# A change to a kernel

A Trainium2 kernel in raw Bass. Each change is traced through the code before it is run; then its result is given, and at the end why.

## The inputs

From the reference program:

~~~python
D_MODEL = 1024
BATCH = 1
SEQ = 512
DEPTH = 1
HEAD_DIM = 64
ATT_WIDTH = D_MODEL // 2
RWKV_WIDTH = D_MODEL - ATT_WIDTH
ATT_HEADS = ATT_WIDTH // HEAD_DIM
RWKV_HEADS = RWKV_WIDTH // HEAD_DIM
MIX_WIDTH = ATT_WIDTH + RWKV_WIDTH
DILATED_PATTERNS = ((128, 1), (512, 4), (2048, 16))
DECAY_LORA = 64
AAA_LORA = 64
GATE_LORA = 128
SHIFT_WIDTH = 3 * RWKV_WIDTH + DECAY_LORA + AAA_LORA + GATE_LORA
IN_WIDTH = 3 * ATT_WIDTH + SHIFT_WIDTH
PEER_N_KEYS = 128
PEER_N_EXPERTS = PEER_N_KEYS * PEER_N_KEYS
PEER_HEADS = 8
PEER_KEY_DIM = 256
PEER_TOPK = 16
PEER_TOKEN_BLOCK = 128
NORM_EPS = 1e-6
LNX_EPS = 64e-5
MASK_VALUE = -1e30
RET_W = 3 * D_MODEL // 8
RET_HEADS = RET_W // HEAD_DIM
HGRN_W = 3 * D_MODEL // 8
HGRN_HEADS = HGRN_W // HEAD_DIM
HGRN_DK = HEAD_DIM
GLA_W = D_MODEL // 4
GLA_HEADS = GLA_W // HEAD_DIM
GLA_DK = HEAD_DIM // 2
GLA_QK = GLA_HEADS * GLA_DK
GLA_GATE_RANK = 16
GLA_TAU = 16.0
D_MIX = RET_W + HGRN_W + GLA_W
CHUNK = 64
ROPE_BASE = 10000.0
def setup_inputs(seed=0):
    out = dict(first_inputs(seed))
    for name, value in second_inputs(seed + 1).items():
        if name != "x":
            out[name + "_2"] = value
    return out
def setup_inputs(seed=0):
    import zlib
    import numpy as np
    out = dict(_drawn_inputs(seed))
    spreads = {}
    factors = {'norm1_g': 4.017,
     'q_norm_g': 8.0,
     'k_norm_g': 8.0,
     'w_decay_up': 6.894,
     'k_k': 3.93,
     'k_a': 3.237,
     'lnx_g': 8.0,
     'lnx_b': 8.0,
     'norm2_g': 8.0,
     'peer_w_query': 3.061,
     'peer_sub_keys1': 3.006,
     'peer_sub_keys2': 3.229,
     'peer_u': 3.38,
     'peer_v': 3.004,
     'norm_mix_2': 5.812,
     'norm_ffn_2': 6.405,
     'ret_norm_2': 8.0,
     'hgrn_norm_2': 8.0,
     'gla_ba_2': 8.0,
     'gla_norm_2': 8.0,
     'router_group_b_2': 8.0,
     'router_expert_b_2': 34.868,
     'norm_final_2': 8.861}
    for name, (base, spread) in spreads.items():
        noise = np.random.default_rng([zlib.crc32(name.encode()), seed]).standard_normal(out[name].shape)
        drawn = base * np.exp(spread * noise) if base else spread * noise
        out[name] = jnp.asarray(drawn.astype(out[name].dtype))
    for name, factor in factors.items():
        out[name] = (out[name] * factor).astype(out[name].dtype)
    return out
~~~

## The kernel

This version passes the check below. Parts that the changes do not touch are left out, as marked.

~~~python
from contextlib import ExitStack
import math
import numpy as np
import concourse.bass as bass
from concourse import mybir
ALU = mybir.AluOpType
ACT = mybir.ActivationFunctionType
AX = mybir.AxisListType
F32 = mybir.dt.float32
F32R = mybir.dt.float32r
I32 = mybir.dt.int32
U32 = mybir.dt.uint32
P = 128
S = 512
TT = S // P
D = 1024
KD = D // P
HD = 64
NEG_LOG_DECAY = math.exp(-0.5)
N_KEYS, PEER_HEADS, TOPK = 128, 8, 16
HK = PEER_HEADS * TOPK
N_EXPERTS, N_GROUPS, PER_GROUP, D_EXPERT = 32, 4, 8, 256
NR = N_GROUPS + N_EXPERTS
MOE_T = 64
MOE_EXTRA = 16
MOE_PAIRS = (N_EXPERTS + MOE_EXTRA) // 2
MOE_PLAIN = N_EXPERTS - MOE_EXTRA
# ... lines 28 to 45 left out
RC = 64
# ... lines 47 to 55 left out
    half = {m: ((r // (2 * m) == c // (2 * m)) & (r % (2 * m) < m) & (c % (2 * m) >= m)) for m in LEVELS}
# ... lines 57 to 73 left out
    bias = np.stack([logs - slope * masked for slope in slopes])
# ... lines 75 to 94 left out
    own = np.where(e < MOE_PLAIN, e, 2 * e - MOE_PLAIN) * MOE_T
    answer = 2 * (np.arange(TT)[None, :, None] * P + r[:, :, None]) + np.arange(2)[None, None, :] - NO_ROW
    row = lambda a: np.broadcast_to(a, (P, len(a)))
# ... lines 98 to 105 left out
        self.bank = [ctx.enter_context(nc.psum_tensor(f"bank{i}", [P, S], F32)) for i in range(8)]
# ... lines 107 to 110 left out
    def sems(self, ctx, *names):
        held = ExitStack()
        found = []
        for name in names:
            n = self.names[name] = self.names.get(name, 0) + 1
            found.append(held.enter_context(self.nc.semaphore(name if n == 1 else f"{name}_{n}")))
        ctx.callback(self.retire, found, held)
        return found if len(found) > 1 else found[0]
# ... lines 119 to 135 left out
        at = VEC_AT[name][0]
# ... lines 137 to 152 left out
        self.core, self.items, self.issued = core, items, 0
# ... lines 154 to 157 left out
    def view(self, i):
        n = self.items[i].shape[1]
        return self.slots[:, i % RING, 0:KD * n].rearrange("p (k n) -> p k n", k=KD)
# ... lines 161 to 169 left out
    def arrived(self, pe, i):
        pe.wait_ge(self.loaded[i % RING], 16 * (i // RING + 1))
def repeat(ap, n):
    return ap.unsqueeze(2).to_broadcast([ap.shape[0], ap.shape[1], n])
def tiled(ap, n):
    return ap.unsqueeze(1).to_broadcast([ap.shape[0], n, ap.shape[1]])
def allocate(core):
    nc = core.nc
    core.x = core.sb("x", [P, KD, S])
    core.vec = core.sb("vec", [P, NVEC])
    core.ident = core.sb("ident", [P, P])
    core.ones = core.sb("ones", [P, P])
    core.headones = core.sb("headones", [P, P])
    core.mod = core.sb("mod", [P, 12 * KD])
    core.gain = core.sb("gain", [P, 4 * KD])
    core.root = core.sb("root", [P, S])
    core.h_rows = nc.dram_tensor("h_rows_kept", (S, D), F32, kind="Internal").ap()
    core.x_kept = nc.dram_tensor("x_kept", (P, KD * S), F32, kind="Internal").ap()
    core.cond_kept = nc.dram_tensor("cond_kept", (1, D), F32, kind="Internal").ap()
    core.answered = nc.dram_tensor("answered", (2 * S, D), F32, kind="Internal").ap()
def tiles_of(core, first, plan):
    found = []
    for i, (kind, evac) in enumerate(plan):
# ... lines 193 to 201 left out
        self.core, self.at, self.conds = core, {}, [None, core.sb("cond_2", [P, D], ctx=st)[:, :]]
        self.dotted, self.added = core.sems(st, "mod_dotted", "mod_added")
# ... lines 204 to 210 left out
        to, loaded, _, other = self.at[n]
# ... lines 212 to 223 left out
        rows, loaded, count, _ = self.at[n]
        if f == 0:
            dve.wait_ge(loaded, count)
        row = rows[:, f * D:f * D + D]
# ... lines 228 to 230 left out
        core = self.core
        dve.wait_ge(self.dotted, hi)
        at = VEC_AT["ada_b"][0]
# ... lines 234 to 242 left out
class LaterModulation:
    FIRST, LAST, PLACES = 64, 96, 3
    AT = [14 + 13 * j // 8 for j in range(32)]
    def __init__(self, core, st):
        self.core, self.made = core, 0
        flat_x = core.x[:, :, :].rearrange("p k t -> p (k t)")
        self.x, self.rows, self.cond = flat_x, [flat_x[:, i * D:i * D + D] for i in range(self.PLACES)], flat_x[:, self.PLACES * D:(self.PLACES + 1) * D]
        self.kept, self.back, self.cond_loaded, self.dotted, self.added = core.sems(st, "x_kept", "x_back", "cond_loaded", "later_dotted", "later_added")
# ... lines 251 to 282 left out
        row = self.rows[j % self.PLACES]
# ... lines 284 to 287 left out
        core, lo, hi = self.core, self.FIRST, self.LAST
        at = VEC_AT["ada_b"][0]
# ... lines 290 to 294 left out
def stage_first(core, zr, qk, v, h, m, bias, bias_loaded):
    nc, ring, x, bank = core.nc, core.ring, core.x, core.bank
    PLAN = [("qk", 0, 4), ("qk", 4, 4), ("z", 12, 2), ("z", 0, 4), ("z", 4, 4), ("z", 8, 4), ("v", 0, 4)]
# ... lines 298 to 310 left out
    gain, shift, rms = core.gain[:, 0:8], core.mod[:, 0:8], core.root
# ... lines 312 to 314 left out
        own = core.sb("mod_rows", [P, 2, 2 * D], ctx=st)
# ... lines 316 to 325 left out
        in_loaded, c_loaded, c2_loaded, c_squashed, squared, summed, logged, inverted, scaled, shifted = core.sems(
            st, "in_loaded", "c_loaded", "c2_loaded", "c_squashed", "squared", "norm_summed", "logged", "inverted", "norm_scaled", "shifted")
        x_loaded, w_first = core.sems(st, "x_loaded0", "x_loaded1"), core.sems(st, "w_first0", "w_first1")
        r_upper, r_split, w_upper, w_split, chunk_used, bank_full = core.sems(
            st, "r_upper", "r_split", "w_upper", "w_split", "chunk_used", "bank_full")
# ... lines 331 to 563 left out
def stage_project(core, first, plan, rhs, only_dve=False, norm=None, root=None, router=None, ahead=None, later=None, rest=None):
    nc, ring = core.nc, core.ring
# ... lines 566 to 568 left out
    ROWS = 3
# ... lines 570 to 575 left out
        r_upper, r_split, w_upper, w_split, chunk_used, act_emptied, dve_emptied = core.sems(
            st, "r_upper", "r_split", "w_upper", "w_split", "chunk_used", "act_emptied", "dve_emptied")
        low_summed, high_summed = core.sems(st, "low_rows_summed", "high_rows_summed")
        bank_full, scaled, shifted, squared, summed, logged = core.sems(st, "bank_full", "norm_scaled", "shifted", "squared", "norm_summed", "logged")
# ... lines 580 to 753 left out
    def evac(eng, psum, f):
        d = dest(f)
        if eng.engine == mybir.EngineType.Activation:
            return eng.activation(d, psum, ACT.Copy)
        return eng.tensor_copy(d, psum)
# ... lines 759 to 764 left out
def stage_attention(core, qk, v, att, m, bias, bias_loaded):
    nc, bank = core.nc, core.bank
# ... lines 767 to 769 left out
    N, PAIR = len(UNITS), 2 * TT
# ... lines 771 to 776 left out
        scored, biased, topped, raised, turned, copied, mixed, inverse, scaled, out_turned, stored, cond_kept = core.sems(
            st, "scored", "biased", "topped", "raised", "turned", "copied", "att_mixed", "inverse", "scaled", "out_turned", "stored", "cond_kept")
# ... lines 779 to 899 left out
    for name, src in (("w_in", "w_in"), ("w_in2", "w_in_2"), ("w_out", "w_out"),
                      ("w_out2", "w_out_2"), ("w_query", "peer_w_query"), ("g_up", "g_up"), ("wa2", "gla_wa2_2")):
# ... lines 902 to 917 left out
        core = Core(nc, dram, ctx)
# ... lines 919 to 925 left out
        core.ring = WeightRing(core, [in1[i] for i in IN1_ORDER] + cuts(dram["w_out"], [512] * 2)
                               + cuts(dram["w_query"], [512] * 4) + [in2[i] for i in IN2_ORDER] + [None]
                               + cuts(dram["w_out2"], [512] * 2))
# ... lines 929 to 933 left out
def first_block(core, first, mixed):
    with ExitStack() as held:
        m = Modulation(core, held)
        with ExitStack() as st:
            zr = core.sb("zr", [P, 14, S], ctx=st)
            with ExitStack() as s2:
                qk = core.sb("qk", [P, KD, S], ctx=s2)
                v = core.sb("v", [P, TT, S], ctx=s2)
                bias, bias_loaded = attention_bias(core, s2)
# ... lines 943 to 947 left out
def stage_rwkv(core, zr, mixed, m):
    nc = core.nc
    R, K, V = 0, 4, 8
# ... lines 951 to 957 left out
def stage_rwkv_scan(core, zr, sig, a, kk, sel, restart, mixed, m):
    nc, bank = core.nc, core.bank
    R, K, V = 0, 4, 8
    ROUNDS, NC, NL = 8, S // RC, len(RLEVELS)
# ... lines 962 to 966 left out
    with ExitStack() as st:
# ... lines 968 to 973 left out
        work = core.sb("rwkv_work", [P, 21, S], ctx=st)
        lent = core.ring.slots[:, :, :].rearrange("p r (j t) -> p (r j) t", t=S)
        own = [work[:, i, :] for i in range(21)]
# ... lines 977 to 981 left out
        ahat, y0, u_sb, states, gain = own[14:19]
# ... lines 983 to 997 left out
        unit_bank = lambda u: bank[4 + u % 4]
# ... lines 999 to 1015 left out
        units = lambda ap: ap.rearrange("p (u t) -> p u t", t=RC)
# ... lines 1017 to 1041 left out
        with nc.Block() as block:
# ... lines 1043 to 1065 left out
            def _(dve):
# ... lines 1067 to 1111 left out
                def level(n, l, h):
# ... lines 1113 to 1118 left out
                    ps = compact(z_bank[h][:, 0:2 * RC], m).rearrange("p (i b) w -> p i b w", i=TT)
# ... lines 1120 to 1305 left out
            def _(act):
# ... lines 1307 to 1336 left out
                def raise_unit(u):
                    act.wait_ge(unit_full, u + 1)
                    act.activation(rates_of_unit(u), unit_bank(u)[:, :], ACT.Tanh, scale=0.5,
                                   bias=half_bias[:, u % 2, 4 * (u // 2 % 2) + u // 4:4 * (u // 2 % 2) + u // 4 + 1]).then_inc(unit_raised, 1)
# ... lines 1341 to 1414 left out
            def _(pe):
                def turn(n, j):
                    f = pair_of(n)
                    src = (zr[:, V + f, :], alpha, beta, kappa)[j]
# ... lines 1419 to 1584 left out
                def sum_squares(f, ps):
                    pe.wait_ge(squared, f + 1)
                    pe.matmul(ps[:, :], core.headones[:, :], rstd[f], start=True, stop=True).then_inc(sq_summed, 1)
                def side(i):
# ... lines 1589 to 1601 left out
                    ps = side_bank((what, f))
                    if what == "sum":
                        sum_squares(f, ps)
                    elif what == "bonus":
                        pe.wait_ge(weighed, f + 1)
                        pe.matmul(ps[:, :], core.headones[:, :], bonus[f], start=True, stop=True).then_inc(b_summed, 1)
                    else:
# ... lines 1609 to 1611 left out
                        pe.matmul(ps[:, :], g_up[:, f * P:f * P + P], gate_in, start=True, stop=True).then_inc(g_full, 1)
# ... lines 1613 to 1625 left out
def stage_residual(core, first, src, gate, router=None, later=None):
    x = core.x
    def evac(half):
        def f(eng, psum, t):
            k = 4 * half + t
# ... lines 1631 to 1637 stand in the diff
    def __init__(self, core, st, sc, idx, gates, scratch, iota):
        self.sc, self.idx, self.gates, self.iota = sc, idx, gates, iota
# ... lines 1640 to 1646 stand in the diff
        small = lambda i: scratch[:, 3, 2 * TOPK * i:2 * TOPK * (i + 1)].rearrange("p (a k) -> p a k", a=2)
        self.val, self.atf, self.partf, self.key = [small(i) for i in range(4)]
        self.best, self.expert, self.near = [scratch[:, 3, i * TOPK:(i + 1) * TOPK] for i in (8, 9, 10)]
        self.at = core.sb("topk_at", [P, 2, TOPK], U32, ctx=st)
        self.pos = core.sb("topk_pos", [P, TOPK], U32, ctx=st)
        self.part = core.sb("topk_part", [P, 2, TOPK], U32, ctx=st)
        self.den = core.sb("gate_den", [P, 1], ctx=st)
    def part_of_head(self, dve, g, part):
        t, h = divmod(g, PEER_HEADS)
        mine = slice(h * TOPK, h * TOPK + TOPK)
        def do(ins):
            self.steps += 1
            ins.then_inc(self.step, 1)
        def settled():
            dve.wait_ge(self.step, self.steps)
        def gated():
            settled()
            dve.sem_inc(self.gate, 1)
        def first_max(values, v):
            gated()
            for r in range(len(v)):
                do(dve.max(v[r][:, 0:8], values[r]))
        def without(values, v, others):
            gated()
            for r in range(len(v)):
                do(dve.match_replace(others[r], v[r][:, 0:8], values[r], self.LOWEST))
        def first_places(values, v, where):
            gated()
            for r in range(len(v)):
                do(dve.max_index(where[r][:, 0:8], v[r][:, 0:8], values[r]))
        def second_max(others, v):
            gated()
            for r in range(len(v)):
                do(dve.max(v[r][:, 8:16], others[r]))
        def second_places(others, v, where):
            gated()
# ... lines 1683 to 1700 stand in the diff
            second_places(two(self.rest), two(self.val), two(self.at))
        elif part == 6:
            settled()
            do(dve.tensor_tensor(self.cand.rearrange("p (a b) -> p a b", a=TOPK), self.val[:, 0, :].unsqueeze(2).to_broadcast(square),
                                 self.val[:, 1, :].unsqueeze(1).to_broadcast(square), ALU.add))
            do(dve.tensor_copy(self.atf, self.at[:, :, :]))
# ... lines 1707 to 1735 left out
        elif part == 15:
# ... lines 1737 to 1740 left out
            settled()
            dve.tensor_copy(self.idx[:, t, mine], self.expert).then_inc(self.head_ready, 1)
            dve.tensor_scalar(self.gates[:, t, mine], self.near, self.den[:, :], None, ALU.mult).then_inc(self.head_ready, 1)
    def raised(self, act, g):
        act.wait_ge(self.near_ready, g + 1)
        act.activation(self.near, self.near, ACT.Exp).then_inc(self.near_raised, 1)
# ... lines 1747 to 1753 stand in the diff
        units += [q3(tile), s3(tile - 1)]
    units += [s3(2 * PEER_HEADS - 1)] + [("turn", 1, g) for g in range(2)]
    return units, early
def stage_peer(core, first, mixed):
    nc, bank, x, ring = core.nc, core.bank, core.x, core.ring
    h2 = mixed
    DEPTH, AHEAD = 8, 2
    OWN, LENT = 7, 2
    SWITCH = 17 * OWN
    HEADS = TT * PEER_HEADS
    N = TT * HK
    ROWS_AT = (84, 94)
    gate2 = core.mod[:, 40:48]
    gain, shift = core.gain[:, 8:16], core.mod[:, 24:32]
    units, EARLY = query_units()
    at_unit = {unit: u for u, unit in enumerate(units)}
    NB, PARTS = 6, 8
    unit_bank = lambda u: bank[2 + u % NB]
# ... lines 1772 to 1776 left out
    scored = lambda g: at_unit[("s0", g // 2, 0)] if g < PEER_HEADS else at_unit[("s3", 2 * (g % PEER_HEADS) + 1, 0)]
# ... lines 1778 to 1781 left out
    with ExitStack() as st:
        idx = core.sb("expert_idx", [P, TT, HK], U32, ctx=st)
        gates = core.sb("expert_gate", [P, TT, HK], ctx=st)
        keys = core.sb("peer_keys", [P, 2 * N_KEYS], ctx=st)
        iota = core.sb("iota16", [P, TOPK], ctx=st)
        scratch = core.sb("topk_scratch", [P, 4, S], ctx=st)
        own = core.sb("expert_rows", [P, OWN, 2 * D], ctx=st)
        hN = core.sb("h_rows", [P, 2, D], ctx=st)
        sc = core.sb("peer_scores", [P, TT, 2 * PEER_HEADS, N_KEYS], ctx=st)
        qa = core.sb("first_queries", [P, 2, 4, P], ctx=st)
        qb = core.sb("later_queries", [P, 2, S - P], ctx=st)
        dot, act_out, weight = [core.sb(name, [P, DEPTH], ctx=st) for name in ("expert_dot", "expert_act", "expert_weight")]
        diag = core.sb("diagonals", [P, DEPTH, P], ctx=st)
        lent = ring.slots[:, (first + 2) % RING, :].rearrange("p (j d) -> p j d", j=LENT)
# ... lines 1796 to 1801 stand in the diff
         act_emptied, squared, summed, rooted, gelu_loaded, row_turned, row_copied) = core.sems(st, *names)
        topk = TopKeys(core, st, sc, idx, gates, scratch, iota)
        squares = lambda t: hN[:, t % 2, :].rearrange("p (k c) -> p k c", k=KD)
        total = bank[6]
        stretches = (slice(0, P), slice(P, S))
        def dest(u):
# ... lines 1808 to 1813 stand in the diff
                return sc[:, 0, :, :].rearrange("p (a h) n -> p a h n", a=2)[:, :, 2 * i:2 * i + 2, :]
            if kind == "q3":
                return qb[:, i % 2, :]
            return sc[:, 1:TT, i % 2 * PEER_HEADS + i // 2, :]
# ... lines 1818 to 1823 stand in the diff
                return ps[:, 0:S - P]
# ... lines 1825 to 1830 stand in the diff
                core.clear_used(sp)
                sp.dma_start(keys[:, :], core.dram["keys"]).then_inc(keys_loaded, 16)
                sp.dma_start(iota[:, :], core.dram["iota16"]).then_inc(iota_loaded, 16)
                ring.load(sp, first + 5)
                sp.wait_ge(keys_loaded, 16)
# ... lines 1836 to 1843 stand in the diff
                        pool.wait_ge(slot_free, earlier[n] + 1)
                    elif j >= OWN:
                        pool.wait_ge(ring.used, first + 3)
                    pool.sem_inc(pool_gate, 1)
                    pool.indirect_dma_start(rows[j], None, core.dram["uv"],
                                            bass.IndirectOffsetOnAxis(idx[:, t, column:column + 1], 0)).then_inc(arrived[j], 16)
                pool.wait_ge(pool_gate, N)
            @block.vector
            def _(dve):
                def invert_block(t):
                    dve.wait_ge(rooted, t + 1)
                    dve.reciprocal(core.root[:, t * P:t * P + P], core.root[:, t * P:t * P + P])
                def add_block(t):
                    for k in range(KD):
                        if k % 4 == 0:
                            dve.wait_ge(y_turned, 2 * t + k // 4 + 1)
# ... lines 1860 to 1874 stand in the diff
                        dve.wait_ge(act_emptied, at_unit[("turn", 1, 1)] + 1)
                    if column == 0 and t >= 2:
                        dve.wait_ge(row_copied, 2 * (t - 1))
                    dve.wait_ge(arrived[slot_of(n)], landed[n])
# ... lines 1879 to 1884 left out
                    if g < HEADS:
                        if n % TOPK == 0:
                            dve.wait_ge(act_emptied, scored(g) + 1)
# ... lines 1888 to 1895 left out
            def _(act):
# ... lines 1897 to 1902 left out
                def root_block(t):
                    act.wait_ge(summed, t + 1)
                    act.activation(core.root[:, t * P:t * P + P], total[:, t * P:t * P + P], ACT.Sqrt, scale=1.0 / D, bias=1e-6).then_inc(rooted, 1)
                def square_block(t):
                    act.wait_ge(dotted, HK * (t + 1))
                    for half in range(2):
                        act.wait_ge(x_added, KD * t + 4 * half + 4)
                        ks = slice(4 * half, 4 * half + 4)
                        act.activation(squares(t)[:, ks, :], x[:, ks, t * P:t * P + P], ACT.Square).then_inc(squared, 1)
                def copy_rows(t, g):
                    act.wait_ge(row_turned, 2 * (t - 2) + g + 1)
                    act.activation(hN[:, t % 2, g * S:g * S + S], bank[7][:, :], ACT.Copy).then_inc(row_copied, 1)
                def copy_unit(u):
# ... lines 1916 to 1929 stand in the diff
                    copy_unit(u)
                act.wait_ge(gelu_loaded, 1)
                for n in range(N):
                    (t, column), j = divmod(n, HK), n % DEPTH
                    if n % TOPK == 0:
                        act.wait_ge(topk.head_ready, 2 * (n // TOPK) + 2)
# ... lines 1936 to 1942 left out
                    act.activation(weight[:, j:j + 1], act_out[:, j:j + 1], ACT.Identity, scale=gates[:, t, column:column + 1]).then_inc(weighed, 1)
# ... lines 1944 to 1946 left out
                    act.activation(diag[:, j, :], core.ident[:, :], ACT.Identity, scale=weight[:, j:j + 1]).then_inc(diagonal, 1)
# ... lines 1948 to 1965 left out
            def _(pe):
# ... lines 1967 to 1980 left out
                def sum_block(t):
                    for k in range(KD):
                        pe.wait_ge(squared, 2 * t + k // 4 + 1)
                        mm = pe.matmul(total[:, t * P:t * P + P], core.ones[:, :], squares(t)[:, k, :], start=k == 0, stop=k == KD - 1)
                    mm.then_inc(summed, 1)
                def first_query(u, part):
                    i = units[u][1]
                    w = ring.view(first + i)
                    if part == 0:
# ... lines 1990 to 1998 stand in the diff
                    w = ring.view(first + tile // 4)
                    pe.wait_ge(shifted, KD + k + 1)
                    f = tile % 4
                    return pe.matmul(unit_bank(u)[:, 0:S - P], w[:, k, f * P:f * P + P], h2[:, k, P:S], start=k == 0, stop=k == KD - 1)
                def first_scores(u):
                    i = units[u][1]
                    pe.wait_ge(keys_loaded, 16)
                    pe.wait_ge(act_emptied, at_unit[("q0", i, 0)] + 1)
# ... lines 2007 to 2012 left out
                def later_scores(u):
                    tile = units[u][1]
                    half = tile % 2
                    pe.wait_ge(act_emptied, at_unit[("q3", tile, 0)] + 1)
# ... lines 2017 to 2020 left out
                def turn(u):
                    _, i, g = units[u]
                    pe.wait_ge(shifted, KD * (2 if i else 1))
                    for j in range(4):
                        mm = pe.transpose(unit_bank(u)[:, j * P:j * P + P], h2[:, 4 * g + j, i * P:i * P + P], core.ident[:, :])
                    return mm
                def step(u, part):
# ... lines 2028 to 2034 stand in the diff
                    elif kind == "s0":
                        mm = first_scores(u)
                    elif kind == "s3":
                        mm = later_scores(u)
                    else:
                        mm = turn(u)
                    if part == PARTS - 1 or kind not in ("q0", "q3"):
                        mm.then_inc(bank_full, 1)
# ... lines 2043 to 2048 stand in the diff
                        pe.wait_ge(act_emptied, len(units))
                    if column == 0 and t >= 2:
                        pe.wait_ge(y_copied, 2 * t - 2)
                    pe.wait_ge(diagonal, n + 1)
                    for half in range(2):
                        mm = pe.matmul(bank[2 * (t % 2) + half][:, :], diag[:, j, :], rows[slot_of(n)][:, D + half * S:D + half * S + S],
# ... lines 2055 to 2066 left out
def second_block(core, first, mixed, out):
    nc = core.nc
    with ExitStack() as st:
# ... lines 2070 to 2077 left out
        rest = LaterModulation(core, st)
        ahead = MixerAhead(core, st, zt, zg, mixed)
        stage_project(core, first, plan, mixed, norm=(core.gain[:, 16:24], core.mod[:, 48:56]), ahead=ahead, rest=rest)
        stage_mixer(core, zt, zg, v, mixed, core.ring.slots[:, (first + len(plan) - 1) % RING, :], ahead, first + len(plan), gate_tiles, rest)
    with ExitStack() as st:
        router = Router(core)
# ... lines 2084 to 2086 left out
        router.experts_semaphores()
        stage_experts(core, router, out, mixed)
class MixerAhead:
# ... lines 2090 to 2100 left out
    def __init__(self, core, st, zt, zg, mixed):
        self.core, self.zt, self.zg = core, zt, zg
# ... lines 2103 to 2109 left out
        self.keys = zg[:, 3:6, :]
        (self.angles_loaded, self.wa_loaded, self.rot_loaded, self.restart_loaded, self.step_sem, self.lb_shift, self.lb_raised, self.sig_done, self.floored,
         self.u_full, self.u_biased, self.u_abs, self.u_logged, self.q_raised, self.reduced, self.turned_angle, self.logged, self.low_logged,
         self.sine_done, self.cosine_done, self.rot_full, self.rot_added) = core.sems(
# ... lines 2114 to 2129 left out
    def on_scalar(self, act, c, emptied_by):
        core, zg, keys, logs, low, u = self.core, self.zg, self.keys, self.logs, self.low, self.u
        if c == 9:
            act.wait_ge(self.lb_shift, 1)
            act.activation(self.lb[:, 2, :], self.lb[:, 2, :], ACT.Exp).then_inc(self.lb_raised, 1)
        if 13 <= c < 16:
            if c == 13:
                emptied_by(act, self.KEYS)
            act.activation(logs[:, c - 13, :], keys[:, c - 13, :], ACT.Sigmoid).then_inc(self.sig_done, 1)
        if 16 <= c < 19:
            act.wait_ge(self.sig_done, c - 15)
            act.activation(keys[:, c - 16, :], keys[:, c - 16, :], ACT.Sigmoid, scale=-1.0).then_inc(self.sig_done, 1)
        if c == 27:
            act.wait_ge(self.u_full, 1)
            act.activation(u[:, 0, :], core.bank[self.U_BANK][:, :], ACT.Identity, bias=core.col("gla_ba_2")).then_inc(self.u_biased, 1)
# ... lines 2145 to 2153 left out
        if c == 35:
            act.wait_ge(self.u_abs, 1)
            act.activation(u[:, 1, :], u[:, 1, :], ACT.Exp, scale=-1.0).then_inc(self.u_logged, 1)
        if c == 37:
            act.wait_ge(self.u_logged, 1)
            act.activation(u[:, 1, :], u[:, 1, :], ACT.Ln, bias=1.0).then_inc(self.u_logged, 1)
        if 38 <= c < 41:
            act.wait_ge(self.floored, 3)
            act.activation(logs[:, c - 38, :], logs[:, c - 38, :], ACT.Ln).then_inc(self.logged, 1)
        if 41 <= c < 44:
            act.activation(low[:, c - 41, :], low[:, c - 41, :], ACT.Ln).then_inc(self.low_logged, 1)
    def on_vector(self, dve, c, r_split, emptied_by):
        core, zg, zt, keys, logs, low, u, lb = self.core, self.zg, self.zt, self.keys, self.logs, self.low, self.u, self.lb
# ... lines 2167 to 2248 left out
        bank = self.core.bank
# ... lines 2250 to 2265 left out
def stage_mixer(core, zt, zg, v, mixed, lent, ahead, first, gate_tiles, rest):
    nc, bank = core.nc, core.bank
    NC, NL = S // RC, len(MIX_LEVELS)
    GATED, GLA, RET, UNITS = 3, 3, 4, 7
    ring = core.ring
# ... lines 2271 to 2277 left out
    with ExitStack() as st:
# ... lines 2279 to 2287 left out
        part = place[19:21]
        by_column = lambda ap: ap.rearrange("p (d c) -> p d c", c=NC)
        total = [by_column(ap) for ap in part]
        keys = zg[:, 3:6, :]
        sq = [zg[:, 0, :], zg[:, 1, :], zg[:, 2, :], zg[:, 9, :], zg[:, 10, :], zg[:, 3, :], zg[:, 4, :], zg[:, 5, :]]
        ROWS = [3, 4, 5, 6, 7, 0, 1, 2]
# ... lines 2294 to 2315 left out
        units = lambda ap: ap.rearrange("p (u t) -> p u t", t=RC)
# ... lines 2317 to 2323 left out
        with nc.Block() as block:
            @block.sync
            def _(sp):
                core.clear_used(sp)
                def heads_of_v(first, last, sem):
                    for h in range(2):
                        for p in range(2):
                            src = v[half_rows(p), :, :].rearrange("p i (f h d) -> p i f h d", h=2, d=HD)[:, :, first:last, h, :]
# ... lines 2332 to 2349 left out
            def _(act):
# ... lines 2351 to 2363 left out
                def copy_keys(g):
                    for n in pairs(g):
                        width = NC * (32 if g == GLA else HD)
                        act.wait_ge(ke_turned, rows_to(g) + n + 1)
                        ps = turn_bank(g, n)
# ... lines 2369 to 2439 left out
            def _(dve):
# ... lines 2441 to 2491 left out
                def merge(g, j):
                    for n in pairs(g):
# ... lines 2494 to 2502 left out
                        else:
                            m = MIX_LEVELS[j - 1]
                            ps = bank[no % 4][:, 0:S // 2].rearrange("p (u b w) -> p u b w", u=NC, w=m)
# ... lines 2506 to 2522 left out
                def gate(j):
                    row = mixed[:, ROWS[j], :]
# ... lines 2525 to 2527 left out
                def scale(j):
                    row = mixed[:, ROWS[j], :]
# ... lines 2530 to 2714 left out
class Router:
    def __init__(self, core):
        self.core = core
        new = lambda name: core.ctx.enter_context(core.nc.semaphore(name))
        (self.loaded, self.zeroed, self.weighed, self.row_summed, self.square_summed, self.scored, self.scored_copied) = [
            new(name) for name in ("router_loaded", "router_zeroed", "router_weighed", "row_summed", "square_summed", "logits_scored", "scored_copied")]
        self.w_arrived = [new(f"expert_arrived{s}") for s in range(MOE_SLOTS)]
    def experts_semaphores(self):
        core = self.core
# ... lines 2724 to 2741 left out
        core = self.core
        self.gain, self.shift = gain, shift
# ... lines 2744 to 2746 left out
        self.shifted = core.sb("router_shifted", [P, KD, NR], ctx=st)
# ... lines 2748 to 2753 left out
        self.table = core.sb("dispatch", [P, N_EXPERTS + MOE_EXTRA + P + MOE_PAIRS + 2 * TT + 1], ctx=st)
# ... lines 2755 to 2759 left out
        _, u, e = unit_of(m)
# ... lines 2761 to 2797 left out
    def score(self, pe, squares, x_ready, last):
        x, weighted, ones = self.core.x, self.weighted, self.sum_column
# ... lines 2800 to 2825 left out
    rest = iter(range(3, plain))
# ... lines 2827 to 2832 left out
    n, part = divmod(m, 2 * MOE_UNITS)
    u, half = divmod(part, 2)
# ... lines 2835 to 2839 left out
    nc, bank, T, N = core.nc, core.bank, MOE_T, MOE_PAIRS
    r = router
    iota, earlier, table = r.iota, r.earlier, r.table
# ... lines 2843 to 2850 left out
        n, part = divmod(m, 2 * MOE_UNITS)
# ... lines 2852 to 2861 left out
        root = core.sb("token_root", [P, TT], ctx=st)
        lg = core.sb("logits", [P, TT, NR], ctx=st)
        bias = core.sb("logit_bias", [P, NR], ctx=st)
# ... lines 2865 to 2871 left out
        at = core.sb("expert_at", [P, TT, 8], U32, ctx=st)
# ... lines 2873 to 3298 left out
~~~

## The check

Each version is built for the chip and then run in the instruction-level simulator with its race detector on. The run must end, and the outputs must be finite and agree with the reference within bounds. A version can fail by a data race, a semaphore race, a deadlock, NaN or inf, wrong values, a read of memory that it has not written, or a refusal by the build. The simulator fills memory that was never written with NaN and refuses most reads of bytes that still belong to an earlier tile.

## Change 1, to the kernel above

~~~diff
--- before.py
+++ after.py
@@ -1631,7 +1631,7 @@
             return eng.scalar_tensor_tensor(out=x[:, k, :], in0=psum, scalar=gate[:, k:k + 1], in1=x[:, k, :],
                                             op0=ALU.mult, op1=ALU.add)
         return f
-    stage_project(core, first, [("T", [evac(0)] * 4), ("T", [evac(1)] * 4)], src, only_dve=True, root=core.root if router is None else None, router=router, later=later)
+    stage_project(core, first, [("T", [evac(0)] * 4), ("T", [evac(1)] * 4)], src, only_dve=True, router=router, later=later)
 class TopKeys:
     LOWEST = -3.0e38
     PARTS = 16
@@ -1640,7 +1640,6 @@
         self.step, self.gate, self.near_ready, self.near_raised, self.head_ready = core.sems(
             st, "topk_step", "topk_gate", "near_ready", "near_raised", "head_ready")
         self.steps = 0
-        self.row = scratch[:, 0, 0:2 * N_KEYS].rearrange("p (a n) -> p a n", a=2)
         self.rest = scratch[:, 0, 2 * N_KEYS:4 * N_KEYS].rearrange("p (a n) -> p a n", a=2)
         self.cand, self.cand_rest = scratch[:, 1, 0:TOPK * TOPK], scratch[:, 1, TOPK * TOPK:2 * TOPK * TOPK]
         self.pick = scratch[:, 2, :].rearrange("p (k a) -> p k a", a=TOPK)
@@ -1683,18 +1682,15 @@
             for r in range(len(v)):
                 do(dve.max_index(where[r][:, 8:16], v[r][:, 8:16], others[r]))
         two = lambda ap: [ap[:, 0, :], ap[:, 1, :]]
+        row = [self.sc[:, t, h, :], self.sc[:, t, PEER_HEADS + h, :]]
         square = [P, TOPK, TOPK]
         p4 = self.pick.rearrange("p (a k) b -> p a k b", a=2)
-        if part == 0:
-            settled()
-            sc = self.sc[:, t, :, :].rearrange("p (a h) n -> p a h n", a=2)[:, :, h, :]
-            do(dve.tensor_copy(self.row, sc))
-        elif part == 1:
-            first_max(two(self.row), two(self.val))
+        if part == 1:
+            first_max(row, two(self.val))
         elif part == 2:
-            without(two(self.row), two(self.val), two(self.rest))
+            without(row, two(self.val), two(self.rest))
         elif part == 3:
-            first_places(two(self.row), two(self.val), two(self.at))
+            first_places(row, two(self.val), two(self.at))
         elif part == 4:
             second_max(two(self.rest), two(self.val))
         elif part == 5:
@@ -1747,7 +1743,8 @@
 def query_units():
     q0, s0 = lambda i: ("q0", i, 0), lambda i: ("s0", i, 0)
     q3, s3 = lambda tile: ("q3", tile, 0), lambda tile: ("s3", tile, 0)
-    units = [q0(0), ("turn", 0, 0), ("turn", 0, 1), s0(0), q0(1), s0(1), q3(0), q3(1), s3(0), q3(2), s3(1)]
+    units = [(kind, h, 0) for h in range(2) for kind in ("raw", "offset", "raw_scores")]
+    units += [("turn", 0, 0), ("turn", 0, 1), q0(1), s0(1), q3(0), q3(1), s3(0), q3(2), s3(1)]
     early = len(units)
     units += [q0(2), q3(3), s0(2), s3(2), q3(4), s3(3), q3(5), s3(4), q3(6), s3(5), q3(7), s3(6), q0(3), s3(7), q3(8), s0(3)]
     for tile in range(9, 2 * PEER_HEADS):
@@ -1796,6 +1793,16 @@
         rows = [own[:, j, :] for j in range(OWN)] + [lent[:, j, :] for j in range(LENT)]
         arrived = [core.ctx.enter_context(nc.semaphore(f"rows_arrived{j}")) for j in range(OWN + LENT)]
         y = qa[:, :, :, :].rearrange("p i f t -> p (i f t)")
+        work = own[:, OWN - 1, :]
+        gx = work[:, 0:KD * (P + 1)].rearrange("p (k t) -> p k t", t=P + 1)
+        raw = [work[:, 1032 + 258 * h:1032 + 258 * (h + 1)].rearrange("p (f t) -> p f t", t=P + 1) for h in range(2)]
+        offset = qb[:, :, 0:2 * N_KEYS]
+        added, root_column, table = work[:, 1548:1548 + P], work[:, 1676:1677], work[:, 1677:1680]
+        first_squares = diag[:, :, :]
+        later_squares = own[:, OWN - 3:OWN - 1, :].rearrange("p a d -> p (a d)")[:, 0:KD * (S - P)].rearrange("p (k t) -> p k t", t=S - P)
+        gained, shift_placed, first_squared, later_squared, first_added, first_summed, later_summed, first_ranged, first_rooted, later_rooted = core.sems(
+            st, "gained", "shift_placed", "first_squared", "later_squared", "first_added", "first_summed", "later_summed", "first_ranged", "first_rooted", "later_rooted")
+        root_spread, head_scored, head_scaled = core.sems(st, "root_spread", "head_scored", "head_scaled")
         names = ["keys_loaded", "iota_loaded", "pool_gate", "scaled", "shifted", "slot_free", "dotted", "gelued", "weighed", "diagonal", "y_copied",
                  "y_turned", "x_added", "bank_full", "act_emptied", "squared", "norm_summed", "rooted", "gelu_loaded", "row_turned", "row_copied"]
         (keys_loaded, iota_loaded, pool_gate, scaled, shifted, slot_free, dotted, gelued, weighed, diagonal, y_copied, y_turned, x_added, bank_full,
@@ -1808,6 +1815,10 @@
             kind, i, g = units[u]
             if kind == "turn":
                 return hN[:, i % 2, g * S:g * S + S]
+            if kind == "raw":
+                return raw[i]
+            if kind == "offset":
+                return offset[:, i, :]
             if kind == "q0":
                 return qa[:, i % 2, :, :].rearrange("p f t -> p (f t)")
             if kind == "s0":
@@ -1818,6 +1829,12 @@
         def shaped(u):
             kind = units[u][0]
             ps = unit_bank(u)
+            if kind == "raw":
+                return ps[:, 0:2 * (P + 1)].rearrange("p (f t) -> p f t", t=P + 1)
+            if kind == "offset":
+                return ps[:, 0:2 * N_KEYS]
+            if kind == "raw_scores":
+                return ps[:, 0:2 * N_KEYS].rearrange("p (a n) -> p a n", a=2)
             if kind == "s0":
                 return ps[:, :].rearrange("p (a h n) -> p a h n", a=2, h=2)
             if kind == "q3":
@@ -1825,6 +1842,8 @@
             if kind == "s3":
                 return ps[:, 0:S - P].rearrange("p (t n) -> p t n", t=TT - 1)
             return ps[:, :]
+        head_scores = lambda h: sc[:, 0, :, :].rearrange("p (a h) n -> p a h n", a=2)[:, :, h, :]
+        head_offset = lambda h: offset[:, h, :].rearrange("p (a n) -> p a n", a=2)
         with nc.Block() as block:
             @block.sync
             def _(sp):
@@ -1836,8 +1855,20 @@
                 sp.wait_ge(iota_loaded, 16)
             @block.gpsimd
             def _(pool):
+                pool.tensor_copy(gx[:, :, P:P + 1], shift.unsqueeze(2)).then_inc(shift_placed, 1)
+                pool.wait_ge(first_rooted, 2)
+                for half in range(2):
+                    ks = slice(4 * half, 4 * half + 4)
+                    pool.tensor_tensor(h2[:, ks, 0:P], x[:, ks, 0:P], tiled(core.root[:, 0:P], 4), ALU.mult).then_inc(root_spread, 1)
+                pool.wait_ge(head_scaled, 1)
+                pool.tensor_tensor(head_scores(1), head_scores(1), head_offset(1), ALU.add).then_inc(head_scored, 1)
                 for n in range(N):
                     (t, column), j = divmod(n, HK), slot_of(n)
+                    if n == OWN - 3:
+                        pool.wait_ge(later_summed, 1)
+                    if n == OWN - 1:
+                        pool.wait_ge(act_emptied, at_unit[("raw_scores", 1, 0)] + 1)
+                        pool.wait_ge(later_rooted, 2)
                     if n % TOPK == 0:
                         pool.wait_ge(topk.head_ready, 2 * (n // TOPK) + 2)
                     if earlier[n] is not None:
@@ -1860,15 +1891,30 @@
                         xk = x[:, k, t * P:t * P + P]
                         dve.scalar_tensor_tensor(out=xk, in0=bank[4 + k // 4][:, (k % 4) * P:(k % 4) * P + P],
                                                  scalar=gate2[:, k:k + 1], in1=xk, op0=ALU.mult, op1=ALU.add).then_inc(x_added, 1)
-                for ts in stretches:
-                    for k in range(KD):
-                        dve.scalar_tensor_tensor(out=h2[:, k, ts], in0=x[:, k, ts], scalar=gain[:, k:k + 1], in1=core.root[:, ts],
-                                                 op0=ALU.mult, op1=ALU.mult).then_inc(scaled, 1)
+                for k in range(KD):
+                    dve.tensor_scalar(gx[:, k, 0:P], x[:, k, 0:P], gain[:, k:k + 1], None, ALU.mult).then_inc(gained, 1)
+                dve.wait_ge(first_squared, 1)
+                dve.tensor_reduce(added, first_squares.rearrange("p k t -> p t k"), AX.X, ALU.add).then_inc(first_added, 1)
+                dve.wait_ge(first_ranged, 2)
+                dve.reciprocal(root_column, root_column).then_inc(first_rooted, 1)
+                dve.reciprocal(core.root[:, 0:P], core.root[:, 0:P]).then_inc(first_rooted, 1)
                 dve.wait_ge(iota_loaded, 16)
-                for g in range(AHEAD):
-                    dve.wait_ge(act_emptied, scored(g) + 1)
-                    for part in range(topk.PARTS):
-                        topk.part_of_head(dve, g, part)
+                dve.wait_ge(first_rooted, 1)
+                u = at_unit[("raw_scores", 0, 0)]
+                dve.wait_ge(act_emptied, at_unit[("offset", 0, 0)] + 1)
+                dve.wait_ge(bank_full, u + 1)
+                dve.scalar_tensor_tensor(out=head_scores(0), in0=shaped(u), scalar=root_column, in1=head_offset(0),
+                                         op0=ALU.mult, op1=ALU.add).then_inc(head_scored, 1)
+                dve.wait_ge(head_scored, 1)
+                for part in range(topk.PARTS):
+                    topk.part_of_head(dve, 0, part)
+                dve.wait_ge(later_rooted, 2)
+                for k in range(KD):
+                    dve.scalar_tensor_tensor(out=h2[:, k, P:S], in0=x[:, k, P:S], scalar=gain[:, k:k + 1], in1=core.root[:, P:S],
+                                             op0=ALU.mult, op1=ALU.mult).then_inc(scaled, 1)
+                dve.wait_ge(head_scored, 2)
+                for part in range(topk.PARTS):
+                    topk.part_of_head(dve, 1, part)
                 for n in range(N):
                     (t, column), j = divmod(n, HK), n % DEPTH
                     if column == 0 and t == 1:
@@ -1916,14 +1962,45 @@
                     act.wait_ge(bank_full, u + 1)
                     if u in last_of_item:
                         act.sem_inc(ring.used, 1)
+                    if units[u] == ("raw_scores", 0, 0):
+                        act.wait_ge(head_scored, 1)
+                        act.sem_inc(act_emptied, 1)
+                        return
+                    if units[u] == ("raw_scores", 1, 0):
+                        act.wait_ge(first_rooted, 1)
+                        act.activation(head_scores(1), shaped(u), ACT.Identity, scale=root_column).then_inc(head_scaled, 1)
+                        act.wait_ge(head_scaled, 1)
+                        act.sem_inc(act_emptied, 1)
+                        return
                     act.activation(dest(u), shaped(u), ACT.Copy).then_inc(act_emptied, 1)
-                for i, ts in enumerate(stretches):
-                    for k in range(KD):
-                        act.wait_ge(scaled, i * KD + k + 1)
-                        act.activation(h2[:, k, ts], h2[:, k, ts], ACT.Identity, bias=shift[:, k:k + 1]).then_inc(shifted, 1)
+                def square_later(half):
+                    ks = slice(4 * half, 4 * half + 4)
+                    act.activation(later_squares[:, ks, :], x[:, ks, P:S], ACT.Square, scale=D ** -0.5).then_inc(later_squared, 1)
+                act.activation(first_squares, x[:, :, 0:P], ACT.Square, scale=D ** -0.5).then_inc(first_squared, 1)
+                act.activation(table[:, 0:1], core.ones[:, 0:1], ACT.Sqrt)
+                square_later(0)
                 for u in range(EARLY):
+                    if u == at_unit[("offset", 0, 0)]:
+                        act.wait_ge(first_summed, 1)
+                        act.activation(root_column, bank[1][:, 0:1], ACT.Sqrt, bias=1e-6).then_inc(first_ranged, 1)
+                        act.activation(core.root[:, 0:P], bank[1][:, P:2 * P], ACT.Sqrt, bias=1e-6).then_inc(first_ranged, 1)
+                    if u == at_unit[("raw", 1, 0)]:
+                        square_later(1)
+                        for k in range(KD):
+                            act.wait_ge(root_spread, k // 4 + 1)
+                            act.activation(h2[:, k, 0:P], h2[:, k, 0:P], ACT.Identity, scale=gain[:, k:k + 1], bias=shift[:, k:k + 1]).then_inc(shifted, 1)
+                    if u == at_unit[("q0", 1, 0)]:
+                        act.activation(table[:, 1:2], core.ones[:, 0:1], ACT.Exp)
+                        topk.raised(act, 0)
+                        act.activation(table[:, 2:3], core.ones[:, 0:1], ACT.Ln)
+                        act.wait_ge(later_summed, 1)
+                        act.activation(core.root[:, P:S], bank[0][:, 0:S - P], ACT.Ln, bias=1e-6).then_inc(later_rooted, 1)
+                        act.wait_ge(later_rooted, 1)
+                        act.activation(core.root[:, P:S], core.root[:, P:S], ACT.Exp, scale=-0.5).then_inc(later_rooted, 1)
                     if u == at_unit[("q3", 0, 0)]:
-                        topk.raised(act, 0)
+                        for k in range(KD):
+                            act.wait_ge(scaled, k + 1)
+                            act.activation(h2[:, k, P:S], h2[:, k, P:S], ACT.Identity, bias=shift[:, k:k + 1]).then_inc(shifted, 1)
                     if u == at_unit[("s3", 0, 0)]:
                         topk.raised(act, 1)
                         act.activation(act_out[:, 0:1], core.ones[:, 0:1], ACT.Gelu).then_inc(gelu_loaded, 1)
@@ -1990,9 +2067,37 @@
                         ring.arrived(pe, first + i)
                     f = part // 2
                     for k in range(part % 2 * 4, part % 2 * 4 + 4):
-                        if u == 0 and part < 2:
-                            pe.wait_ge(shifted, k + 1)
+                        pe.wait_ge(shifted, KD)
                         mm = pe.matmul(unit_bank(u)[:, f * P:f * P + P], w[:, k, f * P:f * P + P], h2[:, k, 0:P], start=k == 0, stop=k == KD - 1)
+                    return mm
+                def raw_query(u):
+                    h = units[u][1]
+                    w = ring.view(first)
+                    if h == 0:
+                        ring.arrived(pe, first)
+                        pe.wait_ge(shift_placed, 1)
+                    for f in range(2):
+                        at = (2 * h + f) * P
+                        for k in range(KD):
+                            pe.wait_ge(gained, k + 1)
+                            mm = pe.matmul(unit_bank(u)[:, f * (P + 1):(f + 1) * (P + 1)], w[:, k, at:at + P], gx[:, k, :], start=k == 0, stop=k == KD - 1)
+                    return mm
+                def sum_first():
+                    pe.wait_ge(first_added, 1)
+                    pe.matmul(bank[1][:, 0:1], added, core.ones[:, 0:1], start=True, stop=True)
+                    pe.matmul(bank[1][:, P:2 * P], core.ones[:, :], added, start=True, stop=True).then_inc(first_summed, 1)
+                def sum_later():
+                    for k in range(KD):
+                        pe.wait_ge(later_squared, k // 4 + 1)
+                        mm = pe.matmul(bank[0][:, 0:S - P], core.ones[:, :], later_squares[:, k, :], start=k == 0, stop=k == KD - 1)
+                    mm.then_inc(later_summed, 1)
+                def raw_scores(u):
+                    kind, h, _ = units[u]
+                    pe.wait_ge(keys_loaded, 16)
+                    pe.wait_ge(act_emptied, at_unit[("raw", h, 0)] + 1)
+                    for half in range(2):
+                        q = raw[h][:, half, 0:P] if kind == "raw_scores" else raw[h][:, half, P:P + 1].to_broadcast([P, P])
+                        mm = pe.matmul(unit_bank(u)[:, half * N_KEYS:half * N_KEYS + N_KEYS], q, keys[:, half * N_KEYS:half * N_KEYS + N_KEYS], start=True, stop=True)
                     return mm
                 def later_query(u, k):
                     tile = units[u][1]
@@ -2028,7 +2133,11 @@
                     kind = units[u][0]
                     if part == 0 and u >= NB:
                         pe.wait_ge(act_emptied, u - NB + 1)
-                    if kind == "q0":
+                    if kind == "raw":
+                        mm = raw_query(u)
+                    elif kind in ("offset", "raw_scores"):
+                        mm = raw_scores(u)
+                    elif kind == "q0":
                         mm = first_query(u, part)
                     elif kind == "q3":
                         mm = later_query(u, part)
@@ -2043,6 +2152,10 @@
                 for u in range(EARLY):
                     for part in range(PARTS if units[u][0] in ("q0", "q3") else 1):
                         step(u, part)
+                    if units[u] == ("raw", 0, 0):
+                        sum_first()
+                    if units[u] == ("turn", 0, 1):
+                        sum_later()
                 for n in range(N):
                     (t, column), j = divmod(n, HK), n % DEPTH
                     if column == 0 and t == 1:
~~~

### Trace

1. The diff, in order.
 - `stage_residual` drops `root=core.root`, so `core.root` must be made in `stage_peer`.
 - `TopKeys` loses `self.row` and part 0. Parts 1 to 3 read `sc` directly.
 - `query_units` replaces `q0(0)` and `s0(0)` by raw, offset and raw_scores for heads 0 and 1.
 - New aliases: `gx`, `raw`, `added`, `root_column` and `table` in `own` slot 6, `later_squares` in slots 4 and 5, `first_squares` in `diag`, `offset` in `qb`. Thirteen semaphores are added.
 - `dest` and `shaped` gain cases. Pool gets `shift_placed`, `root_spread`, the add for head 1, and waits at n = 4 and n = 6.
 - DVE gets gain, reduction, reciprocals, head 0, then `scaled`, then head 1.
 - ACT gets squares, roots and new copy cases. PE gets `raw_query`, `sum_first`, `sum_later` and `raw_scores`, using banks 0 and 1.

2. Unit numbers: raw0=0, offset0=1, raw_scores0=2, raw1=3, offset1=4, raw_scores1=5, turn00=6, turn01=7, q0(1)=8, s0(1)=9, q3(0)=10, q3(1)=11, s3(0)=12, q3(2)=13, s3(1)=14. Banks are 2+u%6: units 0 to 5 take banks 2 to 7, and unit 6 returns to bank 2 after `act_emptied` reaches 1. Banks 0 and 1 are outside this set. `scored(0)` would fail as a key, but its calls for g = 0 and 1 were removed. The remaining printed call belongs to the main loop, whose g formula is left out.

3. Sizes. `gx` is 8*129 = 1032 elements, the raws end at 1548, `added` at 1676, `root_column` is 1676 and `table` ends at 1680, below 2048. `later_squares` takes 8*384 = 3072 of 4096. A raw bank holds 258 columns, 1032 bytes. Its two accumulation groups run one after the other, so the second `start` clears bits of a finished group only; the Trainium skill's PSUM page says bits are cleared, not data. No tile grows.

4. Does the start deadlock? DVE makes `gained` 1..8 and Pool `shift_placed`. PE makes raw0. ACT posts `first_squared`, DVE posts `first_added`, PE `sum_first` posts `first_summed`. ACT copies raw0, then at u=1 makes both roots (`first_ranged` 2). DVE inverts (`first_rooted` 1, 2). ACT copies offset0 (`act_emptied` 2), and PE fills bank 4 (`bank_full` 3). DVE computes head 0 and posts `head_scored` 1, which frees ACT at u=2. At u=3 ACT waits for `root_spread`, which Pool can post after `first_rooted` 2. At u=8 ACT waits `near_ready` 1, which DVE reaches without needing `head_scored` 2. `later_summed` comes from PE after turn01, whose squares were issued at u=0 and u=3. No cycle.

5. Can `head_scored` be met by the wrong increment? DVE adds one and Pool adds one. Pool first does `pool.wait_ge(head_scaled, 1)`, and ACT reaches that activation only after its own `act.wait_ge(head_scored, 1)`. Hence DVE's increment is always first. The `act.sem_inc(act_emptied, 1)` at u=2 follows DVE's wait for 2, and at u=5 follows `head_scaled`; the counts stay in order.

6. Operands. Pool's added operations touch SBUF only: `gx`, `shift`, `h2`, `x`, `core.root`, `sc`, `offset`. PSUM is read by DVE in the head 0 operation and by ACT elsewhere. The stationary operand with a repeated column has a zero step in the free dimension, not in partitions. `root_column` is per token: `added` as stationary against a column of ones sums the 128 partitions for each token. The mean comes from `scale=D ** -0.5` before squaring. The offset is key times W times shift, outside the root. The algebra agrees with gain*x*root + shift.

7. Later root: ACT writes Ln(mean + 1e-6), waits `later_rooted` 1, then Exp with scale -0.5, which is the inverse root. DVE waits `later_rooted` 2 before `scaled`. In-place use is ordered.

8. Reuse of `own`. The n = 4 gather waits `later_summed`, after PE has read the squares. Gather n = 6 waits `act_emptied` 6 and `later_rooted` 2. The `gx` and `raw` reads of PE precede `bank_full` 6, and the `table` writes precede the later ACT operations. Closed. `diag` is rewritten by ACT only after `first_summed`, hence after DVE's reduction.

9. The removed `act_emptied` wait for s0(0) also covered `hN` for t = 0. DVE's `later_rooted` 2 comes from ACT after the copies at u=6 and u=7, so the first dot has its rows.

10. `TopKeys`: part 1 opens with `gated()`, which settles, so losing part 0's settle is harmless. Rows `h` and `PEER_HEADS + h` match the s3 destination `i % 2 * PEER_HEADS + i // 2`. Head 1 waits `head_scored` 2. s0(1) writes heads 2 and 3, disjoint from Pool's head 1.

11. Reuse of `qb`, half 0. `offset[:, 0, :]` is read by DVE in the head 0 operation. q3(0) writes `qb[:, 0, :]` from ACT at u=10, after `act.wait_ge(scaled, k + 1)` up to 8. Those scalings follow DVE's `dve.wait_ge(head_scored, 1)`, so the read is finished.

12. Reuse of `qb`, half 1. Pool reads elements 0:256 of `qb[:, 1, :]` in `pool.tensor_tensor(head_scores(1), head_scores(1), head_offset(1), ALU.add)`. ACT at u=11 writes `return qb[:, i % 2, :]` with i=1, elements 0:384. Which wait puts the write after the read? Completion of the read is announced only by `head_scored` 2. ACT waits `head_scored` only for 1. At u=10 ACT needs `scaled` 8, but DVE issues `scaled` before `dve.wait_ge(head_scored, 2)`. At u=11 `copy_unit` waits `bank_full` 12.

13. Can `bank_full` 12 carry it? PE's q3(1) waits `act_emptied` 6 and `shifted` 9..16; the ring item it uses was waited for at raw0. `act_emptied` 6 is incremented by ACT after `head_scaled`, which starts Pool's add and does not end it. `shifted` comes from ACT after `scaled`. s0(1) waits on ACT and the keys, q0(1) on ACT and its ring item. The first ACT event that depends on `head_scored` 2 is `topk.raised(act, 1)` at u=12, through DVE's head 1, one unit too late. Pool's other postings, `shift_placed` and `root_spread`, precede the add. The overview page of the Trainium skill says engines are parallel and ordered by semaphores alone. So the read by Pool and the write by ACT are unordered.

14. Weighing. Start chain, semaphore counts, `own` reuse and arithmetic close. What remains is a missing edge on `qb[:, 1, 0:256]`. In time, Pool's add would normally finish long before u=11, so values would likely be right, but no wait guarantees it, and a detector that follows semaphores should report it. The forecast is a data race between Pool's read of `offset[:, 1, :]` and ACT's q3(1) copy.

Verdict before the run: it fails with a data race (chance of passing: 23 in 100).

### Result

The version failed with a data race.

~~~text
RaceCondition: Single-core race (core 0)
WRITE(later_queries) without proper synchronization with prior op READ(later_queries) which is Pool instruction #54, but this WRITE is only synchronized with Pool instructions through #53.
Prior Instruction I-9028 :  PL TensorTensor wait:S[head_scaled]>=1 out=[dt.float32@peer_scores_set+128:[[8192, 128], [1024, 2], [1, 128]]] in=[dt.float32@peer_scores_set+128:[[8192, 128], [1024, 2], [1, 128]], dt.float32@later_queries_set+384:[[768, 128], [1, 256]]] op=AluOpType.add  update:S[head_scored]++1
Current Instruction I-15222 : ACT Activation wait:S[bank_full_3]>=12 out=[dt.float32@later_queries_set+384:[[768, 128], [1, 384]]] in=[dt.float32@bank7_set:[[512, 128], [1, 384]], 0, 1, 0] func=ActivationFunctionType.Copy  update:S[act_emptied_2]++1
~~~

## Trying a fix

Steps 12 and 13 found it: Pool #54, I-9028, reads `later_queries` from +384, the half that I-15222 writes for `q3(1)` after only `bank_full_3` 12. The repair must make ACT wait for `head_scored` 2, the add's completion, before that copy.

~~~diff
--- before.py
+++ after.py
@@ -2002,4 +2002,6 @@
                             act.wait_ge(scaled, k + 1)
                             act.activation(h2[:, k, P:S], h2[:, k, P:S], ACT.Identity, bias=shift[:, k:k + 1]).then_inc(shifted, 1)
+                    if u == at_unit[("q3", 1, 0)]:
+                        act.wait_ge(head_scored, 2)
                     if u == at_unit[("s3", 0, 0)]:
                         topk.raised(act, 1)
~~~

`head_scored` reaches 2 only when Pool's add completes, since that add itself waits for DVE's first increment through `head_scaled`, so the copy is ordered after the read. Pool's add needs `head_scaled`, which ACT posts at unit 5, so a wait at unit 11 closes no cycle. No space or count changes. The remaining risk is a later fault behind the first, in left-out lines or in the values of the reordered root and score arithmetic. Chance of passing: 85 in 100.

The patched version passed the check.

The run confirms that `act.wait_ge(head_scored, 2)` ahead of unit 11 cures the race; the patched version was not run on a chip. The cause's "after only" fits the waits printed on the instruction: ACT had also waited for `scaled` 8 and others, none of which covers the add. The wait gives up the freedom of the q3(1) copy to overlap Pool's add. It could also stand at unit 10, where it would hold q3(0) too.

## Why change 1 failed

Engines run in parallel and meet only through semaphores, as the overview page of the Trainium skill says. A write over a buffer that another engine reads must therefore be ordered after the end of that read, here by a wait for the count posted then or through a chain of waits that starts from it. Before the change Pool did not read `qb`, so no such edge was needed. A chip is exposed too: a late add would take query values as offsets for head 1. Whether this happens depends on timing, and no run on a chip is shown.

The trace in hindsight. The verdict before the run was right, and by the real cause. Step 12 decided it with the overlap of elements 0:256 and 0:384 and the missing wait for `head_scored` 2; step 13 followed `bank_full` 12 back and found no edge.

One small false item stands in step 4: "squares were issued at u=0 and u=3". `square_later(0)` stands before `for u in range(EARLY)`; only `square_later(1)` is at u=3. The deadlock argument is unchanged. Step 13's list of Pool's other postings leaves out `pool_gate` and the gathers' `arrived`, which come after the add; no printed wait takes either to ACT before unit 11, so its conclusion stands. Step 6's "by ACT elsewhere" holds only for the operations the change adds: in `add_block`, DVE also reads PSUM, banks 4 and 5.

The pass of the patched version bears out the conclusions of steps 3 to 11 in the simulator. Step 2 left the main loop's `scored(g)` on a left-out formula for g. Step 14's timing remark, "would normally finish long before u=11", was a guess; no run timed it.

To carry over. When a change lends a buffer to a second engine's read, find the semaphore that marks the end of that read, and check that the next writer waits for that count, directly or through a chain of waits; a semaphore that only starts the read, or a wait placed after the write on the writer's queue, does not order it.
